# A change to a kernel

A Trainium2 kernel in Tile for eight cores. Each change is traced through the code before it is run; then its result is given, and at the end why.

## The inputs

From the reference program:

~~~python
D_MODEL = 1024
BATCH = 1
SEQ = 256
DEPTH = 2
GRID_W = 64
CTX_LEN = 256
HEAD_DIM = 64
NA_HEADS = 4
WIN_H = 8
WIN_W = 16
GQA_Q_HEADS = 8
GQA_KV_HEADS = 2
GQA_GROUP = GQA_Q_HEADS // GQA_KV_HEADS
MLA_HEADS = 4
MLA_Q_RANK = 256
MLA_KV_RANK = 128
MLA_NOPE_DIM = 64
MLA_ROPE_DIM = 32
MLA_V_DIM = 64
ROPE_THETA = 10000.0
Q_BLOCK = 128
N_BRANCHES = 3
FFN_DIM = 2816
N_EXPERTS = 8
TOP_K = 2
EXPERT_DIM = 2816
EXPERT_ROW_BLOCK = 256
NORM_EPS = 1e-6
N_DENSE = (DEPTH + 1) // 2
N_MOE = DEPTH // 2
NA_WIDTH = NA_HEADS * HEAD_DIM
GQA_WIDTH = GQA_Q_HEADS * HEAD_DIM
MLA_WIDTH = MLA_HEADS * MLA_V_DIM
KV_SIZES = (NA_WIDTH, NA_WIDTH, GQA_KV_HEADS * HEAD_DIM, GQA_KV_HEADS * HEAD_DIM, MLA_KV_RANK, MLA_ROPE_DIM)
Q_SIZES = (NA_WIDTH, GQA_WIDTH, MLA_Q_RANK)
KV_WIDTH = sum(KV_SIZES)
Q_WIDTH = sum(Q_SIZES)
GATE_WIDTH = N_BRANCHES * D_MODEL
IN_WIDTH = KV_WIDTH + Q_WIDTH + GATE_WIDTH
NA_SCALE = HEAD_DIM ** -0.5
GQA_SCALE = HEAD_DIM ** -0.5
~~~

The reference program's inputs, by name, type and shape, before any split over the cores:

~~~text
x: bfloat16 [1, 256, 1024]
c: bfloat16 [1, 1024]
ctx: bfloat16 [1, 256, 1024]
c_ctx: bfloat16 [1024]
w_ada: bfloat16 [2, 1024, 6144]
b_ada: bfloat16 [2, 6144]
norm_mix: bfloat16 [2, 1024]
norm_ffn: bfloat16 [2, 1024]
w_in: bfloat16 [2, 1024, 5024]
q_norm_gqa: bfloat16 [2, 64]
k_norm_gqa: bfloat16 [2, 64]
q_lora_norm: bfloat16 [2, 256]
kv_lora_norm: bfloat16 [2, 128]
w_uq: bfloat16 [2, 256, 384]
w_ukv: bfloat16 [2, 128, 512]
rpb: bfloat16 [2, 4, 15, 31]
w_o_na: bfloat16 [2, 256, 1024]
w_o_gqa: bfloat16 [2, 512, 1024]
w_o_mla: bfloat16 [2, 256, 1024]
w_out: bfloat16 [2, 1024, 1024]
w_ffn_gu: bfloat16 [1, 1024, 5632]
w_ffn_dn: bfloat16 [1, 2816, 1024]
w_router: bfloat16 [1, 1024, 8]
w_moe_gu: bfloat16 [1, 8, 1024, 5632]
w_moe_dn: bfloat16 [1, 8, 2816, 1024]
norm_final: bfloat16 [1024]
~~~

## The kernel

This version passes the check below. Parts that the changes do not touch are left out, as marked.

~~~python
import numpy as np
import concourse.bass as bass
import concourse.tile as tile
from concourse import mybir
F32 = mybir.dt.float32
F16 = mybir.dt.float16
BF = mybir.dt.bfloat16
I32 = mybir.dt.int32
ALU = mybir.AluOpType
ACT = mybir.ActivationFunctionType
AX = mybir.AxisListType
ALL8 = ("core_a", "core_b", "hbm")
GROUPS = [list(range(8))]
EPS = 1e-6
HID = 2816
HC = HID // 8
def input_shard_spec():
    return {
        "x": (None, ALL8, None),
        "ctx": (None, ALL8, None),
        "w_ffn_dn": (None, ALL8, None),
        "w_moe_gu": (None, ALL8, None, None),
        "w_moe_dn": (None, ALL8, None, None),
    }
def _rope_angles(half, pos):
    n_freq = half // 2
    inv = np.power(np.float32(10000.0), -np.arange(n_freq, dtype=np.float32) / np.float32(n_freq)).astype(np.float32)
    rows = (pos // 64).astype(np.float32)
    cols = (pos % 64).astype(np.float32)
    return np.concatenate([rows[:, None] * inv, cols[:, None] * inv], axis=-1).astype(np.float32)
def _tables():
# ... lines 32 to 35 left out
    for c in range(8):
# ... lines 37 to 56 left out
        mask[c] = np.tile(np.where(ok, 0.0, -1e30)[::-1], (4, 1))
# ... lines 58 to 61 left out
def kernel(tc, ins, outs):
    nc = tc.nc
    tab_d = nc.inline_tensor(_tables(), name="core_tab")
    id_d = nc.inline_tensor(np.eye(128, dtype=mybir.dt.np(BF)), name="id_tab")
    bo = np.zeros((128, 128), np.float32)
    bo[:64, :64] = 1.0 / 64
# ... lines 68 to 83 left out
    sp = es.enter_context(tc.sbuf_pool(name="sp", bufs=1))
    pp = es.enter_context(tc.psum_pool(name="pp", bufs=8))
    def ps():
        return pp.tile([128, 512], F32, name="ps", tag="ps")
    wz = cp.tile([128, 512], BF, name="wz")
    nc.vector.memset(wz[:], 0.0)
    def warm(n):
        p = ps()
        for _ in range(n):
            nc.tensor.matmul(p[:], lhsT=wz[:, 0:128], rhs=wz[:], start=True, stop=True)
    onet = cp.tile([128, 1], F32, name="onet")
    nc.vector.memset(onet[:], 1.0)
    epst = cp.tile([128, 1], F32, name="epst")
    nc.vector.memset(epst[:], EPS)
    def log_set():
        tc.keep_in_program_order(nc.scalar.preload_act_table_set("natural_log_exp_and_others"))
    def rsqrt_act(out, ms_psum, tmp):
        nc.scalar.activation(tmp, ms_psum, ACT.Ln, bias=epst[:])
        nc.scalar.activation(out, tmp, ACT.Exp, scale=-0.5)
    pid = nc.sync.partition_id()
    def chunk():
        return wp.tile([128, 4096], BF, name="wc", tag="wc")
    hold = [None]
    def ld(out, src):
        i = nc.sync.dma_start(out, src)
        if hold[0] is not None:
            tc.add_manual_dep(i.ins, hold[0].ins.name, mybir.DependencyInfo(mybir.DependencyClass.Sync, mybir.DependencyReason.DATA), reason="load window")
        return i
    def load_k(src, cols):
        t = chunk()
        v = t[:, 0:8 * cols].rearrange("p (k c) -> p k c", k=8)
        ld(v, src.rearrange("(k p) c -> p k c", p=128))
        return v
    def load_gates(l):
        return load_k(ins["w_in"][l][:, bass.ds(pid * 384 + 1952, 384)], 384)
    def load_wq_misc(l):
        wuq = cp.tile([128, 2, 384], BF, name="wuq", tag="wuq")
        wukv = cp.tile([128, 512], BF, name="wukv", tag="wukv")
        ld(wukv[:], ins["w_ukv"][l])
        ld(wuq[:], ins["w_uq"][l].rearrange("(k p) c -> p k c", p=128))
        return wuq, wukv
    def wq_chunk(l, i):
        return load_k(ins["w_in"][l][:, 512 * i:512 * i + (416 if i == 3 else 512)], 416 if i == 3 else 512)
    def load_wo_only(l):
        wo = []
        for hf in range(2):
            t = chunk()
            v = t[:].rearrange("p (k c) -> p k c", k=8)
            for nm, a0 in (("w_o_na", 0), ("w_o_mla", 2)):
                ld(v[:, a0:a0 + 2, :], ins[nm][l][:, 512 * hf:512 * hf + 512].rearrange("(k p) c -> p k c", p=128))
            for j in range(2):
                ld(v[64 * j:64 * j + 64, 4:8, :], ins["w_o_gqa"][l][256 * j:256 * j + 256, 512 * hf:512 * hf + 512].rearrange("(i p) c -> p i c", p=64))
            wo.append(v)
        return wo
    def load_wout(l):
        return [load_k(ins["w_out"][l][:, 512 * hf:512 * hf + 512], 512) for hf in range(2)]
    def load_wo(l):
        return load_wo_only(l), load_wout(l)
    def load_moe(i):
        tag = {3: "hha", 7: "X2", 8: "X4"}.get(i)
        t = chunk() if tag is None else sp.tile([128, 4096], BF, name="wcx", tag=tag)
# ... lines 145 to 155 left out
    def load_ffn():
        wg = load_k(ins["w_ffn_gu"][0][:, bass.ds(pid * HC, HC)], HC)
        wu = load_k(ins["w_ffn_gu"][0][:, bass.ds(pid * HC + HID, HC)], HC)
        wdt = chunk()
        wd = wdt[:, 0:3072].rearrange("p (j c) -> p j c", j=3)
        ld(wd[:, 0:2, :], ins["w_ffn_dn"][0][0:256, :].rearrange("(j p) c -> p j c", p=128))
        ld(wd[0:96, 2, :], ins["w_ffn_dn"][0][256:352, :])
        return wg, wu, wd
    crow = cp.tile([34, 128], BF, name="crow")
    idb = cp.tile([128, 128], BF, name="idb")
    xin = sp.tile([64, 1024], BF, name="xin", tag="xa")
# ... lines 167 to 175 left out
    rowt = cp.tile([10, 128], BF, name="rowt")
# ... lines 177 to 180 left out
    tab = cp.tile([128, 520], F32, name="tab")
# ... lines 182 to 185 left out
    cst = cp.tile([128, 5, 128], F32, name="cst")
# ... lines 187 to 189 left out
    o1024 = cp.tile([128, 128], F32, name="o1024")
    nc.vector.memset(o1024[:], 1.0 / 1024)
    o256 = cp.tile([128, 128], F32, name="o256")
    nc.gpsimd.memset(o256[:], 1.0 / 256)
    o128 = cp.tile([128, 128], F32, name="o128")
    nc.gpsimd.memset(o128[:], 1.0 / 128)
    warm(6)
    psr = pp.tile([128, 128], BF, name="psr", tag="ps")
    nc.tensor.transpose(psr[:, 0:34], crow[:], idb[0:34, 0:34])
    cpar = cp.tile([128, 34], F32, name="cpar")
    nc.vector.tensor_copy(cpar[:], psr[:, 0:34])
    th = sp.tile([128, 16], F32, name="cth")
    nc.scalar.activation(th[:], cpar[:, 0:16], ACT.Tanh, scale=0.5)
    nc.vector.tensor_scalar(th[:], th[:], 0.5, 0.5, ALU.mult, ALU.add)
    sil = sp.tile([128, 16], F32, name="sil")
    nc.vector.tensor_tensor(sil[:], th[:], cpar[:, 0:16], ALU.mult)
    cv = cp.tile([128, 8, 4], F16, name="cv")
# ... lines 207 to 210 left out
    def ada(w_views, nch, pt, brow, name):
# ... lines 212 to 219 left out
        m0 = sp.tile([128, nch, 4], F32, name=f"m0{name}")
        nc.vector.tensor_copy(m0[:], pv)
        m1 = cp.tile([128, nch, 2], F32, name=f"m1{name}")
        nc.vector.tensor_tensor(m1[:], m0[:, :, 0:2], m0[:, :, 2:4], ALU.add)
        nc.vector.tensor_tensor(m1[:], m1[:], pt[:, brow:brow + nch].unsqueeze(2).to_broadcast([128, nch, 2]), ALU.add)
        allm = cp.tile([128, 8, nch * 2], F32, name=f"all{name}")
# ... lines 226 to 231 left out
    def rms_stats(NT):
        sq = sp.tile([128, 8, 64], F32, name="sq", tag="sq")
        p = ps()
        sk = sp.tile([128, 2, 64], F32, name="sk", tag="sk")
        for h in range(2):
            nc.scalar.activation(sq[:, 4 * h:4 * h + 4, 0:NT], xT[:, 4 * h:4 * h + 4, 0:NT], ACT.Square)
            nc.vector.tensor_reduce(sk[:, h, 0:NT], sq[:, 4 * h:4 * h + 4, 0:NT].rearrange("p k t -> p t k"), axis=AX.X, op=ALU.add)
            nc.tensor.matmul(p[:, 0:NT], lhsT=o1024[:], rhs=sk[:, h, 0:NT], start=(h == 0), stop=(h == 1))
        rstd = sp.tile([128, 64], F32, name="rstd", tag="rstd")
        rsqrt_act(rstd[:, 0:NT], p[:, 0:NT], rstd[:, 0:NT])
        return rstd
    def rms_mod(A, B, NT, rstd=None, low=True):
        G = NT // 32
        xa = sp.tile([128, 8, 64], F32, name="xa", tag="xa")
        t = sp.tile([128, 8, 64], F32, name="h32", tag="h32")
        hh = sp.tile([128, 8, 64], F16, name="hh", tag="hh")
        hl = sp.tile([128, 8, 64], F16, name="hl", tag="hl") if low else None
        def gv(z, h0):
            return z[:, h0:h0 + 4, 0:NT].rearrange("p k (g t) -> p k g t", g=G)
        def bc(m, h0):
            return m[:, h0:h0 + 4, 0:G].unsqueeze(3).to_broadcast([128, 4, G, 32])
# ... lines 253 to 270 left out
    xT = cp.tile([128, 8, 64], F32, name="xT")
    psx = pp.tile([128, 8, 64], BF, name="psx", tag="ps")
# ... lines 273 to 276 left out
    psr2 = pp.tile([128, 128], BF, name="psr2", tag="ps")
    nc.tensor.transpose(psr2[:, 0:10], rowt[:], idb[0:10, 0:10])
    par = cp.tile([128, 10], F32, name="par")
# ... lines 280 to 286 left out
    rowt2 = cp.tile([34, 128], BF, name="rowt2")
    idf = cp.tile([128, 128], F32, name="idf")
    nc.gpsimd.tensor_copy(idf[:], idb[:])
    idh = cp.tile([128, 128], F16, name="idh")
    nc.gpsimd.tensor_copy(idh[:], idb[:])
    rvb = cp.tile([128, 128], BF, name="rvb")
    nc.gpsimd.tensor_copy(rvb[:], cst[:, 4, :])
    rpbt, biasb = [], []
    def load_rpb(l):
        t = cp.tile([128, 4, 64], BF, name=f"rpb{l}")
        for h in range(4):
            off0 = l * 1860 + h * 465 + 7 * 31 + 15 - 31
            src = bass.AP(ins["rpb"][:].tensor if hasattr(ins["rpb"][:], "tensor") else ins["rpb"],
                          off0 - (pid // 2) * 31 - (pid % 2) * 32, [[1, 32], [31, 4], [1, 64]])
            ld(t[32 * h:32 * h + 32], src)
        rpbt.append(t)
    def make_bias(l):
        b = cp.tile([128, 256], BF, name=f"biasb{l}")
        nc.gpsimd.tensor_tensor(
            b[:].rearrange("p (t r c) -> p t r c", t=2, r=8),
            rpbt[l][:].rearrange("p a (r t c) -> p t (a r) c", r=2, t=2),
            maskt.rearrange("p (t r c) -> p t r c", t=2, r=8), ALU.add)
        biasb.append(b)
    par2 = cp.tile([128, 34], F32, name="par2")
    def load_par2():
        ld(rowt2[0:16, :], ins["norm_ffn"].rearrange("l (k p) -> (l k) p", p=128))
        ld(rowt2[16:24, :], ins["norm_final"].rearrange("(k p) -> k p", p=128))
        ld(rowt2[24:28, :], ins["b_ada"][0, bass.ds(pid * 512 + 2048, 512)].rearrange("(k p) -> k p", p=128))
        ld(rowt2[28:34, :], ins["b_ada"][1, bass.ds(pid * 768, 768)].rearrange("(k p) -> k p", p=128))
    def make_par2():
        psr3 = pp.tile([128, 128], BF, name="psr3", tag="ps")
        nc.tensor.transpose(psr3[:, 0:34], rowt2[:], idb[0:34, 0:34])
        nc.vector.tensor_copy(par2[:], psr3[:, 0:34])
    def make_A(gains, sc, name):
        a = cp.tile([128, 8, 2], F32, name=name)
        nc.vector.scalar_tensor_tensor(a[:], sc, 1.0, gains.unsqueeze(2).to_broadcast([128, 8, 2]), ALU.add, ALU.mult)
        return a[:]
    ropes = []
    for l in range(2):
        Cg = cp.tile([128, 2, 64], F32, name=f"Cg{l}")
        Sg = cp.tile([128, 2, 64], F32, name=f"Sg{l}")
        sw = ps()
        nc.tensor.matmul(sw[:, 0:2], lhsT=permg, rhs=par[:, 6 + l:10 + l - 1 + (1 - l):2], start=True, stop=True)
        gsw = sp.tile([128, 2], F32, name="gsw", tag="gsw")
        nc.vector.tensor_copy(gsw[:], sw[:, 0:2])
# ... lines 332 to 335 left out
        if l == 0:
            rmq = cp.tile([96, 2, 64], F32, name="rmq")
            nc.vector.tensor_scalar(rmq[:], rm, float(96 ** -0.5), None, ALU.mult)
        ropes.append((Cg, Sg))
    warm(14)
    NS = 256
    iot = cp.tile([128, NS], F32, name="iot")
    nc.gpsimd.iota(iot[:], pattern=[[1, NS]], base=0, channel_multiplier=0, allow_small_or_imprecise_dtypes=True)
    oneb = cp.tile([128, 128], BF, name="oneb")
    nc.gpsimd.memset(oneb[:], 1.0)
    upb = cp.tile([128, 128], BF, name="upb")
    nc.gpsimd.tensor_copy(upb[:], upper)
    mods = {}
    for l in range(2):
        NT = 64 if l == 0 else 32
        NG = NT // 32
        NV = 2 if l == 0 else 1
# ... lines 353 to 356 left out
        def wcol(k, c0, n):
            t, o = c0 // 512, c0 % 512
            assert o + n <= 512
            return wq[t][:, k, o:o + n]
        Cg, Sg = ropes[l]
        _, hh, hl = rms_mod(A1, B1, 64, rstd0 if l == 0 else None)
        GD = F32
        hha = sp.tile([128, 8, 8, NT], F16, name="hha", tag="hha")
# ... lines 365 to 376 left out
        def proj(out, col_fn, NTk):
            for v, hx in enumerate((hh, hl)):
                for k in range(8):
                    nc.tensor.matmul(out, lhsT=col_fn(k), rhs=hx[:, k, 0:NTk], start=(v == 0 and k == 0), stop=(v == 1 and k == 7))
        cs = sp.tile([128, 3, 64], F32, name="cs", tag="cs")
        csq = sp.tile([128, 3, 64], F32, name="csq", tag="csq")
        crs = sp.tile([128, 128], F32, name="crs", tag="crs")
        cn = sp.tile([128, 3, 64], F32, name="cn", tag="cn")
        chi = sp.tile([128, 3, 64], F16, name="chi", tag="chi")
        clo = sp.tile([128, 3, 64], F16, name="clo", tag="clo")
        krs = sp.tile([96, 64], F32, name="krs", tag="krs")
        def latent(psc_v, a0, a1, n, ones, gcol, rcol):
            nc.scalar.copy(cs[:, a0:a1, 0:n], psc_v)
            nc.scalar.activation(csq[:, a0:a1, 0:n], psc_v, ACT.Square)
            pss = ps()
            for i in range(a0, a1):
                nc.tensor.matmul(pss[:, 0:n], lhsT=ones[:], rhs=csq[:, i, 0:n], start=(i == a0), stop=(i == a1 - 1))
            cr = crs[:, rcol:rcol + n]
            rsqrt_act(cr, pss[:, 0:n], cr)
            for d in (chi, cn):
                for i in range(a0, a1):
                    nc.vector.scalar_tensor_tensor(d[:, i, 0:n], cs[:, i, 0:n], par[:, gcol + i - a0:gcol + i - a0 + 1], cr, ALU.mult, ALU.mult)
            nc.vector.tensor_tensor(clo[:, a0:a1, 0:n], cn[:, a0:a1, 0:n], chi[:, a0:a1, 0:n], ALU.subtract)
# ... lines 400 to 403 left out
        gs = sp.tile([128, 5, 64], F32, name="gs", tag="gs")
        gsq = sp.tile([128, 5, 64], F32, name="gsq", tag="gsq")
        grs = sp.tile([128, 5, 64], F32, name="grs", tag="grs")
        ga = sp.tile([128, 5, 64], F32, name="ga", tag="ga")
        gb = sp.tile([128, 5, 64], F32, name="gb", tag="gb")
        G = sp.tile([128, 2, 4, 32], F32, name="G", tag="G")
        KG = sp.tile([128, 64], F32, name="KG", tag="KG")
        def gnorm(src, a0, a1, n, ti):
# ... lines 412 to 415 left out
            p1v = p1[:, 0:w * n].rearrange("p (a t) -> p a t", a=w)
            nc.tensor.matmul(p1v, lhsT=bones, rhs=gsq[:, a0:a1, 0:n], start=True, stop=True)
            p2 = ps()
            p2v = p2[:, 0:w * n].rearrange("p (a t) -> p a t", a=w)
            nc.tensor.matmul(p2v, lhsT=permg, rhs=gs[:, a0:a1, 0:n], start=True, stop=True)
            rsqrt_act(grs[:, a0:a1, 0:n], p1v, grs[:, a0:a1, 0:n])
            nc.vector.tensor_tensor(ga[:, a0:a1, 0:n], gs[:, a0:a1, 0:n], Cg[:, ti, 0:n].unsqueeze(1).to_broadcast([128, w, n]), ALU.mult)
# ... lines 423 to 432 left out
        QN = sp.tile([64, 4, 64], F32, name="QN", tag="QN")
        KN = sp.tile([64, 4, 64], F32, name="KN", tag="KN")
# ... lines 435 to 439 left out
        pskr = ps()
        nc.tensor.matmul(pskr[64:96, 0:64], lhsT=permm[64:96, 64:96], rhs=krs[64:96, :], start=True, stop=True)
        kr1 = sp.tile([96, 64], F32, name="kr1", tag="kr1")
        nc.vector.tensor_tensor(kr1[64:96, :], krs[64:96, :], rm[64:96, 0, :], ALU.mult)
        kr2 = sp.tile([96, 64], F32, name="kr2", tag="kr2")
        nc.vector.tensor_tensor(kr2[64:96, :], pskr[64:96, 0:64], rm[64:96, 1, :], ALU.mult)
        vsb = sp.tile([64, NV, 640], F16, name="vsb", tag="vsb")
# ... lines 447 to 452 left out
        def vstore(src, c0, c1):
            nc.scalar.copy(vsb[:, 0, c0:c1], src)
            if NV == 2:
                nc.vector.tensor_tensor(vsb[:, 1, c0:c1], src, vsb[:, 0, c0:c1], ALU.subtract)
        vstore(psv[0:64, 0:384], 0, 384)
        wgt = wgate_next
        gf = sp.tile([128, 8, 3, NT], GD, name="gf", tag="X3")
        def gate_tile(b):
            pg_ = ps()
            pgv = pg_[:, 0:8 * NT].rearrange("p (r t) -> p r t", r=8)
            for k in range(8):
                nc.tensor.matmul(pgv, lhsT=wgt[:, k, 128 * b:128 * b + 128], rhs=hha[:, :, k, :], start=(k == 0), stop=(k == 7))
            nc.vector.tensor_scalar(gf[:, :, b, :], pgv, -80.0, None, ALU.max)
        def gates_finish():
# ... lines 467 to 474 left out
            gate = sp.tile([128, 8, 3, NT], GD, name="gate", tag="gate")
# ... lines 476 to 484 left out
        for h in range(4):
            nc.tensor.matmul(psm[0:64, 64 * h:64 * h + 64], lhsT=wukv[:, 128 * h:128 * h + 64], rhs=chi[:, 0, :], start=True, stop=False)
            nc.tensor.matmul(psm[0:64, 64 * h:64 * h + 64], lhsT=wukv[:, 128 * h:128 * h + 64], rhs=clo[:, 0, :], start=False, stop=True)
        psvm = ps()
        wv = wukv[:].rearrange("p (h c) -> p h c", h=4)[:, :, 64:128]
        nc.tensor.matmul(psvm[0:64, 0:256], lhsT=chi[:, 0, :], rhs=wv, start=True, stop=False)
        mup_last = nc.tensor.matmul(psvm[0:64, 0:256], lhsT=clo[:, 0, :], rhs=wv, start=False, stop=True)
        vstore(psvm[0:64, 0:256], 384, 640)
        KM = sp.tile([96, 4, 64], F32, name="KM", tag="KM")
        nc.scalar.copy(KM[0:64], psm[0:64, 0:256].rearrange("p (h t) -> p h t", h=4))
        nc.vector.tensor_tensor(KM[64:96], kr1[64:96, :].unsqueeze(1).to_broadcast([32, 4, 64]), kr2[64:96, :].unsqueeze(1).to_broadcast([32, 4, 64]), ALU.add)
        KGa = sp.tile([128, 8, 64], F32, name="KGa", tag="KGa")
        KNa = sp.tile([64, 8, 256], F32, name="KNa", tag="X2")
        KMa = sp.tile([96, 8, 256], F32, name="KMa", tag="X1")
        Va = sp.tile([128, 4, NV, 640], F16, name="Va", tag="X4")
# ... lines 500 to 566 left out
        qms = sp.tile([96, 4, 64], F32, name="qms", tag="qms")
        nc.scalar.copy(qms[:, :, 0:NT], psqv)
        psq2 = ps()
        psq2v = psq2[0:96, 0:4 * NT].rearrange("p (h t) -> p h t", h=4)
        nc.tensor.matmul(psq2v, lhsT=permm[0:96, 0:96], rhs=qms[:, :, 0:NT], start=True, stop=True)
        QM = sp.tile([96, 4, 64], F32, name="QM", tag="QM")
        qm2 = sp.tile([96, 4, 64], F32, name="qm2", tag="qm2")
# ... lines 574 to 582 left out
        y = sp.tile([128, 8, 64], F16, name="y", tag="qm2")
        yl = sp.tile([128, 8, 64], F16, name="yl", tag="KN")
        ys2 = [y, yl][0:NV]
        py = [ps() for _ in range(NG)]
        def scores(g, grp):
# ... lines 588 to 591 left out
            S = ps()
            if grp[0] == "G":
                j = int(grp[1])
                kv = KGa[:].rearrange("d r (t p) -> d t r p", p=16)[64 * j:64 * j + 64, t0:4]
                nc.tensor.matmul(S[:, 0:nk], lhsT=G[64 * j:64 * j + 64, g].rearrange("p a t -> p (a t)"), rhs=kv, start=True, stop=True)
            else:
                Q, Ka, rws = (QN, KNa, 64) if grp == "N" else (QM, KMa, 96)
                nb = grp == "N" and g == 0
                for h in range(4):
                    kv = Ka[:].rearrange("d r (h t p) -> d h t r p", h=4, p=16)[0:rws, h, t0:4]
                    nc.tensor.matmul(S[32 * h:32 * h + 32, 0:nk], lhsT=Q[0:rws, h, q0:q0 + 32], rhs=kv, start=True, stop=not nb, skip_group_check=nb)
                if nb:
                    nc.tensor.matmul(S[:, 0:256], lhsT=rvb[:], rhs=biasb[l][:], start=False, stop=True, skip_group_check=True)
            nmx = sp.tile([128, 1], F32, name="nmx", tag="nmx", bufs=4)
            nc.vector.tensor_reduce(nmx[:], S[:, 0:nk], axis=AX.X, op=ALU.max, negate=True)
            P = sp.tile([128, 512], F16, name="P", tag="PP", bufs=4)
            rs = sp.tile([128, 1], F32, name="rs", tag="rs", bufs=4)
            nc.scalar.activation(P[:, 0:nk], S[:, 0:nk], ACT.Exp, bias=nmx[:], accum_out=rs[:])
            ri = sp.tile([128, 1], F32, name="ri", tag="ri", bufs=4)
            nc.vector.reciprocal(ri[:], rs[:])
            dg = sp.tile([128, 2, 128], F16, name="dg", tag="dg", bufs=4)
# ... lines 613 to 616 left out
        def transposed(it, n):
            g, grp, nt, P, dg = it
            pt = ps()
            for t in range(nt):
                for v in range(NV):
                    nc.tensor.matmul(pt[:, 128 * t:128 * t + 128], lhsT=P[:, 128 * t:128 * t + 128], rhs=dg[:, v, :], start=(v == 0), stop=(v == NV - 1))
            PT = sp.tile([128, 4, 128], F16, name="PT", tag="PT", bufs=3)
            nc.scalar.copy(PT[:, 0:nt, :], pt[:, 0:128 * nt].rearrange("p (t r) -> p t r", t=nt))
            return g, grp, nt, PT
# ... lines 626 to 638 left out
        def gather_y(b):
            for g in range(NG):
                q0 = 32 * g
                if b == 1:
                    views = [(slice(0, 128), slice(4, 8), py[g][:, 0:128].rearrange("p (a q) -> p a q", a=4))]
                else:
                    o, k0 = (128, 0) if b == 0 else (256, 2)
                    views = [(slice(64 * hp, 64 * hp + 64), slice(k0, k0 + 2), py[g][64 * hp:64 * hp + 64, o:o + 128].rearrange("p (a h q) -> p a h q", a=2, h=2)[:, :, hp, :]) for hp in range(2)]
                for r, kk, src in views:
                    nc.scalar.copy(y[r, kk, q0:q0 + 32], src)
                    if NV == 2:
                        nc.vector.tensor_tensor(yl[r, kk, q0:q0 + 32], src, y[r, kk, q0:q0 + 32], ALU.subtract)
        mb = {}
        mh = sp.tile([128, 8, 64], F16, name="mh", tag="qms")
        ml = sp.tile([128, 8, 64], F16, name="ml", tag="hl")
        mhl = [mh, ml][0:NV]
        def out_proj(b):
            a0, a1 = ((0, 2), (4, 8), (2, 4))[b]
            po = ps()
            pov = po[:].rearrange("p (f t) -> p f t", f=8)
            for f in range(8):
                for kk in range(a0, a1):
                    for yi, yy in enumerate(ys2):
                        nc.tensor.matmul(pov[:, f, 0:NT], lhsT=wo[f // 4][:, kk, 128 * (f % 4):128 * (f % 4) + 128], rhs=yy[:, kk, 0:NT], start=(kk == a0 and yi == 0), stop=(kk == a1 - 1 and yi == NV - 1))
            m = sp.tile([128, 8, 64], F32, name="mb", tag=("sq", "xa", "rt")[b])
            for h0 in (0, 4):
                fs = slice(h0, h0 + 4)
                nc.vector.tensor_tensor(m[:, fs, 0:NT], gate[:].rearrange("p r i t -> p (r i) t")[:, 8 * b + h0:8 * b + h0 + 4, :], pov[:, fs, 0:NT], ALU.mult)
                if b == 2:
                    nc.gpsimd.tensor_tensor(m[:, fs, 0:NT], m[:, fs, 0:NT], mb[1][:, fs, 0:NT], ALU.add)
                if b == 0:
                    nc.vector.tensor_tensor(mh[:, fs, 0:NT], m[:, fs, 0:NT], mb[2][:, fs, 0:NT], ALU.add)
                    if NV == 2:
                        pass
            if b == 0 and NV == 2:
                for h0 in (0, 4):
                        fs = slice(h0, h0 + 4)
                        nc.vector.tensor_tensor(m[:, fs, 0:NT], m[:, fs, 0:NT], mb[2][:, fs, 0:NT], ALU.add)
                        nc.vector.tensor_tensor(ml[:, fs, 0:NT], m[:, fs, 0:NT], mh[:, fs, 0:NT], ALU.subtract)
            mb[b] = m
        items = [(g, grp) for grps in (("G0", "G1"), ("M",), ("N",)) for g in range(NG) for grp in grps]
        done = {}
        for b, grps in ((1, ("G0", "G1")), (2, ("M",)), (0, ("N",))):
            done[max(i for i, it in enumerate(items) if it[1] in grps)] = b
        sc_q, pt_q, todo = [], [], []
        for n in range(len(items) + 3):
            if n < len(items):
                sc_q.append(scores(*items[n]))
            if l == 0 and n == 2:
                make_par2()
                mods[0] = ada([(wada_b, 512)], 4, par2, 24, "b")
                hold[0] = trig[0]
                wout = load_wout(0)
                wffn = load_ffn()
                w1a = load_k(ins["w_ada"][1][:, bass.ds(pid * 768, 512)], 512)
                w1b = load_k(ins["w_ada"][1][:, bass.ds(pid * 768 + 512, 256)], 256)
                wq_n = [wq_chunk(1, i) for i in (1, 0)]
            if 2 <= n <= len(items) + 1:
                pt_q.append(transposed(sc_q[n - 2], n))
            if todo:
                out_proj(todo.pop())
            if n >= 3:
                values(pt_q[n - 3])
                if n - 3 in done:
                    gather_y(done[n - 3])
                    todo.append(done[n - 3])
        if l == 1:
            wmoe += [load_moe(i) for i in (7, 8)]
        log_set()
        warm(3)
        out_proj(todo.pop())
        pw = ps()
        pwv = pw[:].rearrange("p (f t) -> p f t", f=8)
        nc.tensor.matmul(pw[:], lhsT=wz[:, 0:128], rhs=wz[:], start=True, stop=True)
        for mi, mm in enumerate(mhl):
            for f in range(8):
                for kk in range(8):
                    nc.tensor.matmul(pwv[:, f, 0:NT], lhsT=wout[f // 4][:, kk, 128 * (f % 4):128 * (f % 4) + 128], rhs=mm[:, kk, 0:NT], start=False, stop=(kk == 7 and mi == NV - 1), skip_group_check=True)
        if l == 0:
            g1, sh2, sc2, g2 = (mods[0][:, 8 * i:8 * i + 8, :] for i in range(4))
        else:
            g1, sh2, sc2, g2 = (mods[1][:, 16 + 8 * i:24 + 8 * i, :] for i in range(4))
        def resid(pv, gt, f0, f1):
            n = f1 - f0
            t = sp.tile([128, 4, 64], F32, name="rt", tag="rt2", bufs=2)
            tv = t[:, 0:n, 0:NT].rearrange("p k (g t) -> p k g t", g=NG)
            nc.vector.tensor_tensor(tv, pv.rearrange("p k (g t) -> p k g t", g=NG), gt[:, f0:f1, 0:NG].unsqueeze(3).to_broadcast([128, n, NG, 32]), ALU.mult)
            nc.vector.tensor_tensor(xT[:, f0:f1, 0:NT], xT[:, f0:f1, 0:NT], t[:, 0:n, 0:NT], ALU.add)
        for h0 in (0, 4):
            resid(pwv[:, h0:h0 + 4, 0:NT], g1, h0, h0 + 4)
        A2 = make_A(par2[:, 8 * l:8 + 8 * l], sc2, f"A2{l}")
        h2, h2hi, _ = rms_mod(A2, sh2, NT, low=False)
        if l == 0:
            h2h = h2hi[:].rearrange("p k t -> p (k t)")
            h2a = sp.tile([128, 8, 512], F16, name="h2a", tag="X2")
            with tc.collective(replica_groups=GROUPS, shared_outs=[h2a[:]], sems=1) as cc:
                (r,) = cc.sems
                cc.remote_dma_broadcast_einops(h2a[:], h2h, remote_sem=r, repeat="R p f -> S p R f")
                cc.wait_inc(r, 16, acquire=[h2a[:]])
                hold[0] = cc.last_trigger
            wg, wu, wd = wffn
            wq = [wq_n[1], wq_n[0], None, wq_chunk(1, 3)]
            wq[2] = wq_chunk(1, 2)
            wuq, wukv = load_wq_misc(1)
            wgate_next = load_gates(1)
            wo_next = load_wo_only(1)
            mods[1] = ada([(w1a, 512), (w1b, 256)], 6, par2, 28, "c")
            warm(14)
            acts = sp.tile([128, 3, 512], F16, name="acts", tag="X3")
            hv = h2a[:].rearrange("p r (k t) -> p k r t", k=8)
            for jt in range(3):
                n = 128 if jt < 2 else 96
                pgt, put = ps(), ps()
                for k in range(8):
                    nc.tensor.matmul(pgt[0:n, :], lhsT=wg[:, k, 128 * jt:128 * jt + n], rhs=hv[:, k], start=(k == 0), stop=(k == 7))
                for k in range(8):
                    nc.tensor.matmul(put[0:n, :], lhsT=wu[:, k, 128 * jt:128 * jt + n], rhs=hv[:, k], start=(k == 0), stop=(k == 7))
                tht = sp.tile([128, 512], F32, name="tht", tag=("xa", "h32")[jt % 2])
                nc.scalar.activation(tht[0:n, :], pgt[0:n, :], ACT.Silu)
                nc.vector.tensor_tensor(acts[0:n, jt, :], put[0:n, :], tht[0:n, :], ALU.mult)
            fo2 = sp.tile([128, 2, 8, 256], F16, name="fo2", tag="hha")
            fr2 = sp.tile([128, 2, 8, 256], F16, name="fr2", tag="X4")
            for hf in range(2):
                fo, fr = fo2[:, hf], fr2[:, hf]
                pds = [ps() for _ in range(4)]
                for jts in ((0, 1), (2,)):
                    for f in range(4):
                        for jt in jts:
                            n = 128 if jt < 2 else 96
                            nc.tensor.matmul(pds[f][:], lhsT=wd[0:n, jt, 512 * hf + 128 * f:512 * hf + 128 * f + 128], rhs=acts[0:n, jt, :], start=(jt == 0), stop=(jt == 2))
                for f in range(4):
                    eng = nc.scalar.copy if f % 2 == 0 else nc.vector.tensor_copy
                    eng(fo[:, :, 64 * f:64 * f + 64], pds[f][:].rearrange("p (r t) -> p r t", r=8))
                with tc.collective(replica_groups=GROUPS, shared_outs=[fr], sems=1) as cc:
                    (r,) = cc.sems
                    cc.remote_dma_broadcast_einops(fr, fo, remote_sem=r, rearrange="R p S f -> S p R f")
                    cc.wait_inc(r, 16, acquire=[fr])
                    ltrig = cc.last_trigger
            for hf in range(2):
                if hf == 1:
                    warm(6)
                pr = ps()
                for R in range(8):
                    nc.tensor.matmul(pr[:, 0:256], lhsT=idh[:], rhs=fr2[:, hf, R, :], start=(R == 0), stop=(R == 7))
                resid(pr[:, 0:256].rearrange("p (k t) -> p k t", k=4), g2, 4 * hf, 4 * hf + 4)
            log_set()
            hold[0] = ltrig
            wout_next = load_wout(1)
        else:
            h2h = h2hi
            ph = pp.tile([32, 1024], F16, name="ph", tag="ps")
            for k in range(8):
                nc.tensor.transpose(ph[:, 128 * k:128 * k + 128], h2h[:, k, 0:32], idh[:])
            h2t = sp.tile([32, 1024], F16, name="h2t", tag="rt")
            nc.vector.tensor_copy(h2t[:], ph[:])
            wrb = sp.tile([128, 8, 8], BF, name="wrb")
            nc.scalar.dma_start(wrb[:], ins["w_router"][0].rearrange("(k p) e -> p k e", p=128))
            wr = sp.tile([128, 8, 8], F32, name="wr")
            nc.vector.tensor_copy(wr[:], wrb[:])
            nc.vector.tensor_tensor(h2[:, :, 0:32], h2[:, :, 0:32], sh2[:, :, 0:1].to_broadcast([128, 8, 32]), ALU.add)
            plg = ps()
            for k in range(8):
                nc.tensor.matmul(plg[0:32, 0:8], lhsT=h2[:, k, 0:32], rhs=wr[:, k, :], start=(k == 0), stop=(k == 7))
            lg = plg[0:32, 0:8]
            m8 = sp.tile([32, 8], F32, name="m8")
            nc.vector.max(m8[:], lg)
            nm1 = sp.tile([32, 1], F32, name="nm1")
            nc.vector.tensor_scalar(nm1[:], m8[:, 0:1], -1.0, None, ALU.mult)
            ex = sp.tile([32, 8], F32, name="ex")
            nc.scalar.activation(ex[:], lg, ACT.Exp, bias=nm1[:])
            den = sp.tile([32, 1], F32, name="den")
            nc.vector.scalar_tensor_tensor(ex[:], lg, m8[:, 1:2], ex[:], ALU.is_ge, ALU.mult, accum_out=den[:])
            nc.vector.reciprocal(den[:], den[:])
            wt = sp.tile([32, 8], F32, name="wt")
            nc.vector.tensor_scalar(wt[:], ex[:], den[:], None, ALU.mult)
            h2ta = sp.tile([128, 2, 1024], F16, name="h2ta", tag="gate")
            wta = sp.tile([128, 2, 8], F32, name="wta")
            with tc.collective(replica_groups=GROUPS, shared_outs=[h2ta[:], wta[:]], sems=2) as cc:
                s0, s1 = cc.sems
                cc.remote_dma_broadcast_einops(h2ta[:], h2t[:], remote_sem=s1, repeat="R (t p) f -> S (R p) t f", sizes=dict(t=2, p=16))
                cc.remote_dma_broadcast_einops(wta[:], wt[:], remote_sem=s0, repeat="R (t p) f -> S (R p) t f", sizes=dict(t=2, p=16))
                cc.wait_inc(s0, 16, acquire=[wta[:]])
                cc.wait_inc(s1, 16, acquire=[h2ta[:]])
                hold[0] = cc.last_trigger
            wmoe += [load_moe(i) for i in range(9, 17)]
            warm(6)
            we8 = sp.tile([128, 2, 8], F32, name="we8")
            nc.vector.tensor_tensor(we8[:], wta[:], eone.unsqueeze(1).to_broadcast([128, 2, 8]), ALU.mult)
            we = sp.tile([128, 2], F32, name="we")
            nc.vector.reduce_sum(we[:], we8[:], axis=AX.X)
            msk = sp.tile([128, 2], F32, name="msk")
            mskb = sp.tile([128, 2], BF, name="mskb")
            nc.vector.tensor_scalar(mskb[:], we[:], 0.0, None, ALU.is_gt)
            nc.vector.tensor_scalar(msk[:], we[:], 0.0, None, ALU.is_gt)
            ppos = ps()
            nc.tensor.matmul(ppos[:, 0:1], lhsT=upb[:], rhs=mskb[:, 0:1], start=True, stop=True)
            nc.tensor.matmul(ppos[:, 1:2], lhsT=upb[:], rhs=mskb[:, 1:2], start=True, stop=False)
            nc.tensor.matmul(ppos[:, 1:2], lhsT=oneb[:], rhs=mskb[:, 0:1], start=False, stop=True)
            pos = sp.tile([128, 2], F32, name="pos")
            nc.vector.tensor_copy(pos[:], ppos[:, 0:2])
            sel = sp.tile([128, 2, NS], F16, name="sel")
            selw = sp.tile([128, 2, NS], F16, name="selw")
            for t in range(2):
                nc.vector.tensor_scalar(sel[:, t, :], iot[:], pos[:, t:t + 1], msk[:, t:t + 1], ALU.is_equal, ALU.mult)
            pcnt = ps()
            nc.tensor.matmul(pcnt[:, 0:2], lhsT=oneb[:], rhs=mskb[:], start=True, stop=True)
            cnt2 = sp.tile([128, 2], F32, name="cnt2")
            nc.vector.tensor_copy(cnt2[:], pcnt[:, 0:2])
            cnt = sp.tile([128, 2], F32, name="cnt")
            nc.vector.tensor_tensor(cnt[:, 0:1], cnt2[:, 0:1], cnt2[:, 1:2], ALU.add)
            cnti = sp.tile([128, 2], I32, name="cnti")
            nc.vector.tensor_scalar(cnti[:, 0:1], cnt[:, 0:1], 1.0, None, ALU.max)
            warm(5)
            tc.keep_in_program_order(nc.scalar.preload_act_table_set("silu_and_others"))
            xs = sp.tile([128, 8, NS], BF, name="xs", tag="X3")
            for k2 in range(4):
                px = ps()
                for kk in range(2):
                    k = 2 * k2 + kk
                    for t in range(2):
                        nc.tensor.matmul(px[:, NS * kk:NS * kk + NS], lhsT=h2ta[:, t, 128 * k:128 * k + 128], rhs=sel[:, t, :], start=(t == 0), stop=(t == 1))
                eng = nc.scalar.copy if k2 % 2 == 0 else nc.vector.tensor_copy
                eng(xs[:, 2 * k2:2 * k2 + 2, :], px[:].rearrange("p (k n) -> p k n", k=2))
            rn = nc.tensor.value_load(cnti[0:1, 0:1], min_val=1, max_val=256)
            shn = nc.tensor.shape_register(0)
            nc.tensor.move_shape([shn], [[(1, rn)]])
            act = sp.tile([128, 22, NS], BF, name="act", tag="X1")
            pgu = [ps() for _ in range(4)]
            for t in pgu:
                nc.tensor.matmul(t[:], lhsT=wz[:, 0:128], rhs=wz[:], start=True, stop=True)
            for j2 in range(11):
                wc, wcu = wmoe[j2]
                pgt, put = pgu[2 * (j2 % 2)], pgu[2 * (j2 % 2) + 1]
                for jj in range(2):
                    for w, dst in ((wc, pgt), (wcu, put)):
                        for k in range(8):
                            nc.tensor.matmul(dst[:, NS * jj:NS * jj + NS].shape_from_register(shn), lhsT=w[:, k, 128 * jj:128 * jj + 128], rhs=xs[:, k, :].shape_from_register(shn), start=(k == 0), stop=(k == 7))
                tht = sp.tile([128, 512], F32, name="tht", tag=("xa", "h32")[j2 % 2])
                nc.scalar.activation(tht[:], pgt[:], ACT.Silu)
                nc.vector.tensor_tensor(act[:, 2 * j2:2 * j2 + 2, :].rearrange("p a n -> p (a n)"), put[:], tht[:], ALU.mult)
            for t in range(2):
                nc.vector.tensor_scalar(selw[:, t, :], iot[:], pos[:, t:t + 1], we[:, t:t + 1], ALU.is_equal, ALU.mult)
            swT = sp.tile([128, 2, 256], F16, name="swT")
            pst = pp.tile([128, 2, 256], F16, name="pst", tag="ps")
            for sc in range(2):
                for t in range(2):
                    nc.tensor.transpose(pst[:, sc, 128 * t:128 * t + 128], selw[:, t, 128 * sc:128 * sc + 128], idh[:])
            nc.vector.tensor_copy(swT[:], pst[:])
            ys = sp.tile([128, 2, 1024], F16, name="ys", tag="gate")
            pyT = [ps() for _ in range(4)]
            for t in pyT:
                nc.tensor.matmul(t[:], lhsT=wz[:, 0:128], rhs=wz[:], start=True, stop=True)
            for j in range(22):
                v, jj = wmoe[11 + j // 4], j % 4
                for f in range(8):
                    nc.tensor.matmul(pyT[f // 2][:, NS * (f % 2):NS * (f % 2) + NS].shape_from_register(shn), lhsT=v[:, jj, 128 * f:128 * f + 128], rhs=act[:, j, :].shape_from_register(shn), start=False, stop=(j == 21), skip_group_check=True)
            ysT = sp.tile([128, 8, NS], F16, name="ysT", tag="hha")
            for f2 in range(4):
                eng = nc.scalar.copy if f2 % 2 == 0 else nc.vector.tensor_copy
                eng(ysT[:, 2 * f2:2 * f2 + 2, :], pyT[f2][:].rearrange("p (f n) -> p f n", f=2))
            for sc in range(2):
                pt2 = pp.tile([128, 1024], F16, name="pt2", tag="ps")
                for f in range(8):
                    nc.tensor.transpose(pt2[:, 128 * f:128 * f + 128], ysT[:, f, 128 * sc:128 * sc + 128], idh[:])
                for hf, eng in enumerate((nc.scalar.copy, nc.vector.tensor_copy)):
                    eng(ys[:, sc, 512 * hf:512 * hf + 512], pt2[:, 512 * hf:512 * hf + 512])
            warm(2)
            mo2 = sp.tile([128, 2, 8, 128], F16, name="mo2", tag="X3")
            mr2 = sp.tile([128, 2, 8, 128], F16, name="mr2", tag="X4")
            def combine(hf):
                for f4 in range(4):
                    f = 4 * hf + f4
                    pd = ps()
                    for sc in range(2):
                        nc.tensor.matmul(pd[:, 0:256], lhsT=ys[:, sc, 128 * f:128 * f + 128], rhs=swT[:, sc, :], start=(sc == 0), stop=(sc == 1))
                    eng = nc.scalar.copy if f % 2 == 0 else nc.vector.tensor_copy
                    eng(mo2[:, hf, :, 32 * f4:32 * f4 + 32].rearrange("p r (t q) -> p t r q", t=2), pd[:, 0:256].rearrange("p (t r q) -> p t r q", t=2, r=8))
            for hf in range(2):
                combine(hf)
            log_set()
            with tc.collective(replica_groups=GROUPS, shared_outs=[mr2[:, 0], mr2[:, 1]], sems=2) as cc:
                for hf in range(2):
                    cc.remote_dma_broadcast_einops(mr2[:, hf], mo2[:, hf], remote_sem=cc.sems[hf], rearrange="R p S f -> S p R f")
                for hf in range(2):
                    cc.wait_inc(cc.sems[hf], 16, acquire=[mr2[:, hf]])
    warm(10)
    gf32 = sp.tile([128, 8, 32], F32, name="gf32", tag="h32")
    sq = sp.tile([128, 8, 64], F32, name="sq", tag="sq")
    sk = sp.tile([128, 2, 64], F32, name="sk", tag="sk")
    pms = ps()
    pts = []
    prs = [ps(), ps()]
    for hf in range(2):
        for R in range(8):
            nc.tensor.matmul(prs[hf][:, 0:128], lhsT=idh[:], rhs=mr2[:, hf, R, :], start=(R == 0), stop=(R == 7))
    for hf in range(2):
        h0, hs4 = 4 * hf, slice(4 * hf, 4 * hf + 4)
        pr = prs[hf]
        resid(pr[:, 0:128].rearrange("p (k t) -> p k t", k=4), g2, h0, h0 + 4)
        nc.scalar.activation(sq[:, hs4, 0:32], xT[:, hs4, 0:32], ACT.Square)
        nc.vector.tensor_tensor(gf32[:, hs4, :], xT[:, hs4, 0:32], par2[:, 16 + h0:20 + h0].unsqueeze(2).to_broadcast([128, 4, 32]), ALU.mult)
        nc.vector.tensor_reduce(sk[:, hf, 0:32], sq[:, hs4, 0:32].rearrange("p k t -> p t k"), axis=AX.X, op=ALU.add)
        po = ps()
        for k in range(4):
            nc.tensor.transpose(po[0:32, 128 * k:128 * k + 128], gf32[:, h0 + k, :], idf[:])
        nc.tensor.matmul(pms[0:32, 0:1], lhsT=sk[:, hf, 0:32], rhs=o1024[:, 0:1], start=(hf == 0), stop=(hf == 1))
        pts.append(po)
    rstd = sp.tile([32, 1], F32, name="rstdf")
    nc.scalar.activation(rstd[:], pms[0:32, 0:1], ACT.Ln, bias=epst[0:32])
    nc.scalar.activation(rstd[:], rstd[:], ACT.Exp, scale=-0.5)
    ob = sp.tile([32, 1024], BF, name="ob", tag="rt")
    nc.scalar.mul(ob[:, 0:512], pts[0][0:32, :], rstd[:])
    nc.vector.tensor_scalar(ob[:, 512:1024], pts[1][0:32, :], rstd[:], None, ALU.mult)
    oa = sp.tile([128, 2, 1024], BF, name="oa", tag="X2")
    with tc.collective(replica_groups=GROUPS, shared_outs=[oa[:]], sems=1) as cc:
        (r,) = cc.sems
        cc.remote_dma_broadcast_einops(oa[:], ob[:], remote_sem=r, repeat="R (t p) f -> S (R p) t f", sizes=dict(t=2, p=16))
        cc.wait_inc(r, 16, acquire=[oa[:]])
    ov = outs[0][0].rearrange("(r t p) d -> t r p d", t=2, p=16)
    for t in range(2):
        eng = nc.sync if t == 0 else nc.scalar
        eng.dma_start(ov[t], oa[:, t, :])
    es.close()
~~~

## The check

Each version is built for the chip and then run in the instruction-level simulator with its race detector on. The run must end, and the outputs must be finite and agree with the reference within bounds. A version can fail by a data race, a semaphore race, a deadlock, NaN or inf, wrong values, a read of memory that it has not written, or a refusal by the build. The simulator fills memory that was never written with NaN and refuses most reads of bytes that still belong to an earlier tile. Tile gives a tile its slot at its first write; tiles of one tag take their slots in the order in which the code first writes them, while other ready work may be reordered; a deadlock over slots is found when the kernel is built.

## Change 1, to the kernel above

~~~diff
--- before.py
+++ after.py
@@ -836,7 +836,7 @@
             nc.tensor.matmul(ppos[:, 1:2], lhsT=oneb[:], rhs=mskb[:, 0:1], start=False, stop=True)
             pos = sp.tile([128, 2], F32, name="pos")
             nc.vector.tensor_copy(pos[:], ppos[:, 0:2])
-            sel = sp.tile([128, 2, NS], F16, name="sel")
+            sel = sp.tile([128, 2, NS], BF, name="sel")
             selw = sp.tile([128, 2, NS], F16, name="selw")
             for t in range(2):
                 nc.vector.tensor_scalar(sel[:, t, :], iot[:], pos[:, t:t + 1], msk[:, t:t + 1], ALU.is_equal, ALU.mult)
@@ -850,18 +850,18 @@
             nc.vector.tensor_scalar(cnti[:, 0:1], cnt[:, 0:1], 1.0, None, ALU.max)
             warm(5)
             tc.keep_in_program_order(nc.scalar.preload_act_table_set("silu_and_others"))
+            rn = nc.tensor.value_load(cnti[0:1, 0:1], min_val=1, max_val=256)
+            shn = nc.tensor.shape_register(0)
+            nc.tensor.move_shape([shn], [[(1, rn)]])
             xs = sp.tile([128, 8, NS], BF, name="xs", tag="X3")
             for k2 in range(4):
                 px = ps()
                 for kk in range(2):
                     k = 2 * k2 + kk
                     for t in range(2):
-                        nc.tensor.matmul(px[:, NS * kk:NS * kk + NS], lhsT=h2ta[:, t, 128 * k:128 * k + 128], rhs=sel[:, t, :], start=(t == 0), stop=(t == 1))
+                        nc.tensor.matmul(px[:, NS * kk:NS * kk + NS].shape_from_register(shn), lhsT=h2ta[:, t, 128 * k:128 * k + 128], rhs=sel[:, t, :].shape_from_register(shn), start=(t == 0), stop=(t == 1))
                 eng = nc.scalar.copy if k2 % 2 == 0 else nc.vector.tensor_copy
                 eng(xs[:, 2 * k2:2 * k2 + 2, :], px[:].rearrange("p (k n) -> p k n", k=2))
-            rn = nc.tensor.value_load(cnti[0:1, 0:1], min_val=1, max_val=256)
-            shn = nc.tensor.shape_register(0)
-            nc.tensor.move_shape([shn], [[(1, rn)]])
             act = sp.tile([128, 22, NS], BF, name="act", tag="X1")
             pgu = [ps() for _ in range(4)]
             for t in pgu:
~~~

### Trace

1. The hunks.
 - Hunk 1: `sel` changes from F16 to BF. It is still `[128, 2, NS]` with 2-byte elements, so 1024 bytes per partition in pool `sp`.
 - Hunk 2: `rn`, `shn` and `move_shape` move from after the `xs` loop to before it.
 - Hunk 3: the gather matmuls now take `px[:, NS*kk:NS*kk+NS].shape_from_register(shn)` as output and `sel[:, t, :].shape_from_register(shn)` as moving operand. Buffers touched: four `px` tiles of tag `ps` (one bank each, pool of 8), `sel`, and `xs` as the reader's target.

2. Does BF alter the values in `sel`? The writer is `nc.vector.tensor_scalar(sel[:, t, :], iot[:], pos[:, t:t + 1], msk[:, t:t + 1], ALU.is_equal, ALU.mult)`. It yields 0 or 1, both exact in BF. `iot` and `pos` stay F32, so the comparison is untouched. The result is a pure column selector as before, and the byte size is unchanged.

3. Is an F16 stationary with a BF moving operand legal? `h2ta` is F16 and `sel` is now BF. The kernel already mixes the two the other way round: `lhsT=wgt[...]` (BF) with `rhs=hha[...]` (F16). Both are 2-byte floats and neither is fp32. The Trainium skill does not state a rule against such a pair, so no refusal is evident here, though the printed lines do not prove its absence.

4. Is the count ready at the new position? `cnti[:, 0:1]` is written by `nc.vector.tensor_scalar(cnti[:, 0:1], cnt[:, 0:1], 1.0, None, ALU.max)`, above `warm(5)`. `value_load` reads `cnti[0:1, 0:1]`, a written element, and Tile orders it behind that write. `move_shape` follows on the tensor engine, before the first use of `shn`. The later users, the gate, up and down matmuls, still see the same register value. The move closes.

5. What shape does the register give? One dimension, step 1, count `rn`. `cnt` is the sum of the two columns of `oneb`-weighted `mskb`, that is, the number of tokens routed to this core's expert. There are 8 x 32 = 256 tokens with TOP_K = 2 over 8 experts, so 512 selections and an average of 64 per core. The bounds are 1 and 256. Barring all 256 tokens choosing one expert, `rn` is below 256; at most two of the eight cores could hold 256.

6. The gather, first trip, k2 = 0, with `rn` = 64 as an example. `px = ps()` is a fresh `[128, 512]` F32 tile, one 2 KiB bank.
 - kk = 0: t = 0 (start) and t = 1 (stop) write columns 0..63.
 - kk = 1: the same pair writes columns 256..319. Its start flag clears the bank's written bits but not data, as the Trainium skill's PSUM page states; the kk = 0 group is already finished, so its sums remain.
 - Columns 64..255 and 320..511 of this tile receive no write.
 Middle trip k2 = 2 and last trip k2 = 3 behave alike, with k = 4, 5 and 6, 7.

7. Does anything read those columns? The evacuation is `eng(xs[:, 2 * k2:2 * k2 + 2, :], px[:].rearrange("p (k n) -> p k n", k=2))`. It reads all 512 columns, by ScalarE for even k2 and VectorE for odd. With `rn` = 64, 384 of 512 columns per partition were not written under this tile.

8. Is there a line that fills the bank first? The two other register-shaped groups do have one: `for t in pgu:` and `for t in pyT:` each issue `nc.tensor.matmul(t[:], lhsT=wz[:, 0:128], rhs=wz[:], start=True, stop=True)` before the shaped matmuls. No such matmul targets `px`. `warm(5)` calls its own `ps()`, so its writes belong to another tile even if the slot coincides. By this time the eight `ps` slots have been used many times, so the unwritten columns hold an earlier tile's data. The suspicion stands.

9. Could the stale columns be harmless because later matmuls use only `rn` columns of `xs`? `xs[:, k, :].shape_from_register(shn)` indeed reads only 0..rn-1, and the final values would not depend on the rest. The read of `px[:]` itself still takes place, earlier, and the check refuses it. So harmless arithmetic does not save it.

10. Remaining places: tag `ps` order is unchanged, with `px` evacuated each trip. No semaphore or collective line is altered. PSUM sharing between TensorE and the copy is on one tile, which Tile orders.

11. Weighing: the mixed dtype and the moved load show no fault. The full-width copy of a partially written `px` is met at k2 = 0 on every core with `rn` below 256, on any schedule. The forecast is a refused read of bytes that still belong to an earlier tile; NaN or wrong values would come only later, if at all.

Verdict before the run: it reads memory that it has not written, or goes out of bounds (chance of passing: 4 in 100).

### Result

The version read memory that it had not written, or went out of bounds.

~~~text
concourse.bass_interp.WorkerFailure: Worker process crashed during simulation: 1 (exit code 1), 3 (exit code 1), 4 (exit code 1), 5 (exit code 1), 6 (exit code 1), 7 (exit code 1), 8 (exit code 1)
Worker 1 raised RuntimeError: Attempt to read data for psum tensor ps_2720 (id: 119) accessed memory that's potentially conflicting with
- ps_2510 (line 87, id: 111)
(The other workers' errors are in this exception's `raised`, and on stderr.)
~~~

## Trying a fix

Steps 7 and 8 hold: `ps_2720` (id 119) is the partly written `px`, and its unwritten columns still belong to `ps_2510` (id 111), another `ps()` tile, allocated on line 87. The repair can write each `px` in full before the shaped matmuls, as `pgu` and `pyT` do.

~~~diff
--- before.py
+++ after.py
@@ -857,4 +857,5 @@
             for k2 in range(4):
                 px = ps()
+                nc.tensor.matmul(px[:], lhsT=wz[:, 0:128], rhs=wz[:], start=True, stop=True)
                 for kk in range(2):
                     k = 2 * k2 + kk
~~~

The zero matmul writes all 512 columns of each `px`, so the copy reads the gathered tokens and zeros. The shaped groups start with a flag that clears bits and keeps data; each is finished before the next starts. No tile or byte is added and the `ps` order is unchanged. The remaining risk is a second fault in the F16 and BF pair or the earlier register load; the kernel already runs a similar pair and the same register shape. Chance of passing: 93 in 100.

The patched version passed the check.

The run confirms that filling each `px` first ends the refused read, and that the fill's zeros and the gather's start flags give right values in the simulator; the patched version was not run on a chip. The patch cures the fault and keeps the narrowed gather, at the price of four full-width matmuls. Neither the BF `sel` nor the moved register load was tested alone, so neither is proven by itself.

## Why change 1 failed

The simulator refuses most reads of a tile where it was not written under its own name: bytes of a reused slot belong to the earlier tile until then. The rule comes from the check's text. Before the change, each gather matmul wrote all `NS` columns of its half, so the two halves filled the bank ahead of the copy.

On a chip the copy would put stale but readable data into the `xs` columns from `rn` on. The gate and up matmuls read `xs[:, k, :].shape_from_register(shn)`, the first `rn` columns only, so the printed code shows the result untouched (not run on a chip).

The trace in hindsight. The forecast was right. Steps 6 to 8 decided it and hold: 64 + 64 written columns of 512 for `rn` = 64 leave 384, and of the register-shaped groups only `pgu` and `pyT` had a filling matmul. Step 1 counts three hunks, but the printed diff has two: its second holds both the moved load and the shaped gather matmuls. Step 3 left the F16 stationary with BF moving operand open; the result settles that the build took it, and the patched version keeps it. Step 5's average of 64 is 512 selections over 8 cores, ties aside; no printed line fixes the `rn` of any one core, so 64 in step 6 is only an example. Seven workers are listed as crashed, 1 and 3 to 8, which fits `rn` below 256 on those and says nothing of the rest. Step 4's moved load stands in the patched version too.

To carry over. When a matmul's output is narrowed to a register's count, compare the columns it writes with those its evacuation reads, and look for writes to that same tile, before the copy, that cover the remaining columns it reads.
